# A change to a kernel

A Trainium2 kernel in raw Bass. Each change is traced through the code before it is run; then its result is given, and at the end why.

## The inputs

From the reference program:

~~~python
D_MODEL = 1024
BATCH = 1
SEQ = 512
DEPTH = 2
DEC_BATCH = 8
DEC_SEQ = 4
PAST_LEN = 4096
PAGE_SIZE = 128
MIX_WIDTH = D_MODEL
H_GLA = 4
DV_GLA = (MIX_WIDTH // 2) // H_GLA
DK_GLA = DV_GLA // 2
GATE_RANK = 16
GATE_TEMP = 16.0
H_RET = 4
DK_RET = (MIX_WIDTH // 2) // H_RET
DV_RET = DK_RET
D_FF = ((8 * D_MODEL // 3 + 127) // 128) * 128
CHUNK = 64
ROPE_BASE = 10000.0
EPS = 1e-6
PROJ_SIZES = (H_GLA * DK_GLA, H_GLA * DK_GLA, H_GLA * DV_GLA, H_GLA * DV_GLA, GATE_RANK,
              H_RET * DK_RET, H_RET * DK_RET, H_RET * DV_RET, H_RET * DV_RET)
PROJ_COLS = sum(PROJ_SIZES)
kernel_name = "hymba_gla_retnet_macaron_step"
_drawn_inputs = setup_inputs
def setup_inputs(seed: int = 0) -> dict:
    key = jax.random.key(seed)
    ks = jax.random.split(key, 16)
    f = jnp.float32
    nrm = lambda k, shape, s: jax.random.normal(k, shape, f) * s
    return {
        "x_prompt": nrm(ks[0], (BATCH, SEQ, D_MODEL), 1.0),
        "x_sample": nrm(ks[1], (DEC_BATCH, DEC_SEQ, D_MODEL), 1.0),
        "state_gla": nrm(ks[2], (DEPTH, DEC_BATCH, H_GLA, DK_GLA, DV_GLA), 2.0),
        "state_ret": nrm(ks[3], (DEPTH, DEC_BATCH, H_RET, DK_RET, DV_RET), 2.0),
        "norm_g": 1.0 + nrm(ks[4], (DEPTH, 6, D_MODEL), 0.05),
        "w1_gu": nrm(ks[5], (DEPTH, D_MODEL, 2 * D_FF), D_MODEL ** -0.5),
        "w1_down": nrm(ks[6], (DEPTH, D_FF, D_MODEL), D_FF ** -0.5),
        "w2_gu": nrm(ks[7], (DEPTH, D_MODEL, 2 * D_FF), D_MODEL ** -0.5),
        "w2_down": nrm(ks[8], (DEPTH, D_FF, D_MODEL), D_FF ** -0.5),
        "w_in": nrm(ks[9], (DEPTH, D_MODEL, PROJ_COLS), D_MODEL ** -0.5),
        "w_a2": nrm(ks[10], (DEPTH, GATE_RANK, H_GLA * DK_GLA), GATE_RANK ** -0.5),
        "b_a": nrm(ks[11], (DEPTH, H_GLA * DK_GLA), 0.1),
        "gn_gla": 1.0 + nrm(ks[12], (DEPTH, H_GLA * DV_GLA), 0.05),
        "gn_ret": 1.0 + nrm(ks[13], (DEPTH, H_RET * DV_RET), 0.05),
        "w_out": nrm(ks[14], (DEPTH, MIX_WIDTH, D_MODEL), MIX_WIDTH ** -0.5),
    }
def setup_inputs(seed=0):
    import zlib
    import numpy as np
    out = dict(_drawn_inputs(seed))
    spreads = {}
    factors = {}
    for name, (base, spread) in spreads.items():
        noise = np.random.default_rng([zlib.crc32(name.encode()), seed]).standard_normal(out[name].shape)
        drawn = base * np.exp(spread * noise) if base else spread * noise
        out[name] = __import__('jax').numpy.asarray(drawn.astype(out[name].dtype))
    for name, factor in factors.items():
        out[name] = (out[name] * factor).astype(out[name].dtype)
    return out
~~~

## The kernel

This version passes the check below. Parts that the changes do not touch are left out, as marked.

~~~python
from contextlib import ExitStack
import concourse.bass as bass
from concourse import mybir
F32 = mybir.dt.float32
F32R = mybir.dt.float32r
U8 = mybir.dt.uint8
ALU = mybir.AluOpType
ACT = mybir.ActivationFunctionType
AX = mybir.AxisListType
P = 128
EPS = 1e-6
LN_EXP = "natural_log_exp_and_others"
# ... lines 13 to 16 left out
CH = 128
LEVELS = (64, 32, 16, 8, 4, 2, 1)
PLAIN_GROUPS = 3
TERM_INPUTS = (4, 5, 6, 0, 1, 2, 3)
C_ORDER = ("c11", "u2", "u3", "u4_c22", "c12", "c21")
class Signal:
    def __init__(self, sem, per_layer):
        self.sem, self.per = sem, per_layer
    def at(self, l, i):
        return l * self.per + (i + 1)
def const_layout(HR, T, TS, NS):
    cols, at = {}, 0
    for name, n in (("ident", P), ("ones", P), ("eps", 1), ("k_decay", HR), ("k_decay_s", HR), ("decay_mask_s", HR * TS),
                    ("batch_mask", NS), ("cos", T), ("sin", T), ("decay_mask", HR * CH), ("q_decay", HR * CH),
                    ("scan_keep", T)):
        cols[name] = (at, at + n)
        at += n
    return cols, at
def trunk_kernel(nc, x_prompt, x_sample, state_gla, state_ret, norm_g, w1_gu, w1_down, w2_gu, w2_down,
                 w_in, w_a2, b_a, gn_gla, gn_ret, w_out, consts, masks,
                 y_prompt, y_sample, gla_p, ret_p, gla_s, ret_s, gammas):
    DEPTH, NS, HG, DKG, DV = state_gla.shape
    HR, DKR = state_ret.shape[2:4]
    TP, D = x_prompt.shape[1:]
    DS = x_sample.shape[1]
    TS = NS * DS
    T = TP + TS
    HALF = T // 2
    TA = 2 * CH
    TOK = (slice(0, TA), slice(TA, T))
    KD = D // P
# ... lines 48 to 53 left out
    QT = HG * DKG // P
    NN = norm_g.shape[1]
    DOWN_KT = [(KF + UNITS - 1 - u) // UNITS for u in range(UNITS)]
# ... lines 57 to 81 left out
    TILE0 = 2 * PLAIN_GROUPS
    NPAIR = KF - TILE0
    TH = T // 2
    KH = KD // 2
    NTERM = len(TERM_INPUTS)
    FIRST_HIGH = 4
    LATE = (NTERM - FIRST_HIGH) * KH
# ... lines 89 to 103 left out
    S = NCH
# ... lines 105 to 119 left out
    with ExitStack() as ctx:
        def sb(name, shape, dt=F32):
            return ctx.enter_context(nc.sbuf_tensor(name, shape, dt))
# ... lines 123 to 131 left out
            return out
        x = sb("x", [P, KD, T])
        raw = sb("raw", [P, UNITS, UNIT_KT, P])
        w_hi = sb("w_hi", [P, SPLIT_SLOTS, UNIT_KT // 2, P], F32R)
        w_lo = sb("w_lo", [P, SPLIT_SLOTS, UNIT_KT // 2, P], F32R)
        TAB0 = cc["cos"][0]
        cst = sb("cst", [P, TAB0])
        late_hi, late_lo = overlay(("late_hi", [P, 2, KH, P], F32R), ("late_lo", [P, 3, KH, P], F32R))
        tab = sb("tab", [P, consts.shape[1] - TAB0])
        msk = sb("msk", [P, masks.shape[1]], U8)
        rstd_pre = sb("rstd_pre", [P, T])
        acc = sb("acc", [P, T])
        low_away, = overlay(("low_away", [P, T], F32R))
        sq = sb("sq", [P, 2, T])
        tmp = sb("tmp", [P, 2, T])
        vecs = sb("vecs", [P, NV])
        chunk_decay = sb("chunk_decay", [P, QT, NCH + NS])
        last_hi, = overlay(("last_hi", [P, KH, P], F32R))
# ... lines 150 to 155 stand in the diff
        ret_state, gla_state, v_gla_s, v_split, k_split = overlay(
            ("ret_state", [P, HR, NS, DV], F32), ("gla_state", [P, QT, NS, DV], F32),
            ("v_gla_s", [TS, HG, P], F32), ("v_split", [P, HA, P], F32R),
            ("k_split", [P, HR * P + QT * P], F32R))
        _, v_spread, k_spread = overlay(
            ("ahead_of_spread", [P, (HR + QT) * NS * DV + HG * P], F32), ("v_spread", [P, HA, P], F32),
            ("k_spread", [P, HR + QT, P], F32))
        xb, = overlay(("xb", [P, NTERM, 2, KH, TH], F32R))
        sb("xs_place", [P, 2 * KD * T])
        h_lo, h_hi = overlay(("h_lo", [P, KF, T], F32R), ("h_hi", [P, KF, T], F32R))
        _, t_2 = overlay(("ahead_of_t_2", [P, (LATE + TILE0) * T], F32), ("t_2", [P, KH, TH], F32))
        _, xn = overlay(("ahead_of_xn", [P, (KF + 9) * T], F32), ("xn", [P, 4, KH, TH], F32))
        x_tok, vec_rows, mask_rows = overlay(("x_tok", [P, NCH + 1, D], F32), ("vec_rows", [P, P], F32),
                                             ("mask_rows", [P, masks.shape[1]], F32))
        y_tok, = overlay(("y_tok", [P, NCH + 1, D], F32))
        (qk_a, b_cum, e_buf, k_lvl, _, q_dec, k_dec, v_t, g_t, q_r, k_r, a_gla, a_gla_s, a_ret_s,
         w_a2_sb) = overlay(
            ("qk_a", [P, 2 * QT, T], F32), ("b_cum", [P, QT, T], F32), ("e_buf", [P, QT, T], F32),
            ("k_lvl", [P, QT, T], F32), ("spare", [P, QT, HALF], F32),
            ("q_dec", [P, QT, T], F32),
            ("k_dec", [P, QT, T], F32),
            ("v_t", [P, HA, T], F32),
            ("g_t", [P, HA, T], F32),
            ("q_r", [P, HR, T], F32), ("k_r", [P, HR, T], F32),
            ("a_gla", [P, 2, NCH, 2, CH], F32),
            ("a_gla_s", [TS, 2, 2, TS], F32), ("a_ret_s", [TS, HR, TS], F32),
            ("w_a2_sb", [2 * GR, QT * P], F32))
        v_tok, k_tok, a_ret, s_ret, o_tok, rms, v_ret_s = overlay(
            ("v_tok", [P, 2, HA, P], F32),
# ... lines 185 to 198 left out
        sb("h_place", [P, 2 * KF * T])
# ... lines 200 to 204 left out
        ps = ctx.enter_context(nc.psum_tensor("ps", [P, 8, 512], F32))
        ps_row = ps.rearrange("p b c -> p (b c)")
        def pair(i):
            at = 2 * i * 512 + 512 - TA
            return ps_row[:, at:at + T]
# ... lines 210 to 219 left out
        kept, u_2, u_3 = rstd_pre[:, 0:TH], acc[:, 0:TH], acc[:, TH:T]
# ... lines 221 to 251 left out
        gate_scaled, up_scaled = sig("gate_scaled", 2 * TILE0), sig("up_scaled", 2 * TILE0)
        gate_silu, h_prod = sig("gate_silu", 2 * TILE0), sig("h_prod", 2 * TILE0)
        xn_ready, t_ready = sig("xn_ready", 2 * KD), sig("t_ready", 2 * 4)
        xb_high, xb_ready = sig("xb_high", 2 * NTERM), sig("xb_ready", 2 * NTERM)
# ... lines 256 to 293 left out
        def wait(eng, signal, l, i):
            eng.wait_ge(signal.sem, signal.at(l, i))
# ... lines 296 to 314 left out
        def sum_place(n, i):
            return ps[:, SUM_BANK[min(n, 2)][i], :].rearrange("p (k m) -> p k m", k=KH)
# ... lines 317 to 322 left out
                wait(eng, outer_ready, l, f * len(POOL_LOWS) + POOL_LOWS.index((n, j)))
            else:
                wait(eng, inner_ready, l, f * len(DVE_LOWS) + DVE_LOWS.index((n, j)))
        def wait_sum(eng, l, f, n, i):
            wait(eng, sum_ready, l, (f * NPAIR + n) * 4 + SUM_ORDER[min(n, 2)].index(i))
        def wait_c(eng, l, f, n, which):
            wait(eng, c_ready, l, (f * NPAIR + n) * len(C_ORDER) + C_ORDER.index(which))
        def wait_slot(eng, l, f, n, j):
            if n:
                wait_done(eng, l, f, n - 1, j)
            elif j < SPLIT_SLOTS:
                eng.wait_ge(split_used[j], 2 * plain_end(l, f) + 1)
            elif (l, f) != (0, 0):
                wait_done(eng, l, f - 1, NPAIR - 1, j)
        def term_source(n, j):
            gate, up = 2 * (n % 2), 2 * (n % 2) + 1
            for i, term in SUM_TERM.items():
                if term == j:
                    return sum_place(n, i)
# ... lines 342 to 347 stand in the diff
            eng.wait_ge(sent_away, 16 * ((2 * l + f) * NAWAY + t - AWAY0 + 1))
        def wait_in_tile(eng, l, t):
            wait_unit(eng, l * GROUPS + (WIN + (t - 1) // UNITS), (t - 1) % UNITS)
        def y_buf(q):
            return y_out if q == 1 else y
        held_ends = [sum(DOWN_KT[:u + 1]) * 2 * P for u in HELD_UNITS]
        needs = [min(n for n, end in enumerate(held_ends) if end >= min((k + 1) * T, held_ends[-1])) for k in range(KD)]
        HELD_PLACE = {k: n for k, n in enumerate(needs) if k == 0 or n != needs[k - 1]}
        STATS_BEHIND = {(l, q): (l, q - 1) if q else (l - 1, 2) for l in range(DEPTH) for q in range(3) if l or q}
        def wait_x(eng, l, q, a, k):
            if l == 0 and q == 0:
                eng.wait_ge(x_ready.sem, a * (KP + 1) + k // 2 + 1)
            else:
                eng.wait_ge(x_ready.sem, X0 + (l * 3 + q - 1) * 2 * KP + a * KP + k // 2 + 1)
        THIRD_OWN, LAST_OWN = {2: w_third}, {2: w_third, 3: w_fourth}
        def weight_place(u, half, k0, n, keep, own=None):
            if own is not None:
                return own[:, k0:k0 + n, 0, :], own[:, k0:k0 + n, 1, :]
            if keep:
                at = sum(DOWN_KT[:u]) + k0
                return held[:, at:at + n, 0, :], held[:, at:at + n, 1, :]
# ... lines 369 to 379 left out
        def _(sp):
# ... lines 381 to 392 left out
            def load_next(l, f, n, e, w_gu, w_down):
# ... lines 394 to 396 left out
                elif e == 0:
# ... lines 398 to 401 left out
                if n < NPAIR:
                    col = (TILE0 + n) * P + e * FF
# ... lines 404 to 413 left out
            def fetch(l, f, part):
                wait_done(sp, l, f, NPAIR - 1, part)
                t0, t1 = AWAY0 + part * KH, min(AWAY0 + (part + 1) * KH, AWAY1)
# ... lines 417 to 419 left out
            def ffn(l, f, w_gu, w_down):
# ... lines 421 to 427 left out
                for n in range(NPAIR):
                    load_next(l, f, n + 2, 1, w_gu, w_down)
                    if AWAY0 <= TILE0 + n - 1 < AWAY1:
                        send_away(l, f, TILE0 + n - 1)
# ... lines 432 to 471 left out
        def _(pool):
# ... lines 473 to 475 left out
            def group(g, kts, order=UNIT_ORDER, keep=(), own={}):
                for i, (u, half) in enumerate(order):
# ... lines 478 to 480 left out
                    pool.tensor_tensor(lo, raw[:, u, k0:k0 + n, :], hi.bitcast(F32), ALU.subtract)\
# ... lines 482 to 488 left out
            def mask_queries(l):
# ... lines 490 to 496 left out
                for n, src, dst in ((QT, q_dec, q_gla_s), (HR, q_r, q_ret_s)):
                    for b0, nb in ((0, NS - 1), (NS - 1, 1)):
                        t0, at, step_ = TP + b0 * DS, b0 * (TS + DS), (TS + DS if nb > 1 else DS)
                        scale = q_decay if n == HR else ones[:, 0:n * DS].rearrange("p (h b t) -> p h b t", h=n, b=1)
                        o = pool.tensor_tensor(
                            dst[:, :, at:at + nb * step_].rearrange("p h (b t) -> p h b t", b=nb)[:, :, :, 0:DS],
# ... lines 503 to 505 left out
            def term_low(l, f, n, j):
                wait_high(pool, l, f, n, j)
                pool.tensor_tensor(term_lo[j], term_source(n, j), term_hi[j].bitcast(F32), ALU.subtract)\
                    .then_inc(outer_ready.sem, 1)
            for l in range(DEPTH):
                for f in range(2):
# ... lines 512 to 514 left out
                    for n, j in POOL_LOWS:
                        if j == 6 and n + 1 < NPAIR:
                            wait_sum(pool, l, f, n + 1, 1)
                        elif j == 6:
                            wait(pool, h_ready, l, f * KF + TILE0 + n - 1)
                        elif (n, j) == (1, 0):
                            wait(pool, h_ready, l, f * KF + TILE0 - 1)
# ... lines 522 to 525 left out
                    if f == 0:
                        wait(pool, a_high, l, 0)
                        pool.tensor_tensor(a_w[:, :, GR:2 * GR], a_raw[:, :, :], a_w[:, :, 0:GR].bitcast(F32),
                                           ALU.subtract).then_inc(a_split.sem, 1)
# ... lines 530 to 537 left out
        def _(pe):
# ... lines 539 to 567 left out
                mm.then_inc(pre_sum.sem, 1)
            def up_chunk(g, par):
                for j in range(2):
                    unit(g, 2 * par + j, KD, xs_hi, xs_lo, 0, 4 * par + 2 * j, True, True)
            def late_sums(n, j):
                return [(n, SUM_TERM[i]) for i, bank in SUM_BANK[min(n, 2)].items() if bank == j and SUM_TERM[i] > j]
            def pair_terms(l, f, n):
                i = f * NPAIR + n
                for j, c_ in enumerate(TERM_INPUTS):
                    wait_term(pe, l, f, n, j)
                    if n == 0:
                        wait(pe, xb_ready, l, f * NTERM + j)
                        if j in (0, 4):
                            wait(pe, up_scaled, l, f * TILE0 + TILE0 - 2 + j // 4)
                    elif j == 0:
                        wait(pe, kept_ready, l, i - 1)
                    else:
                        wait_c(pe, l, f, n - 1, ("c11", "u2", "u4_c22", "u3", "c12", "c21")[j - 1])
                    for m, t in late_sums(n, j):
# ... lines 587 to 593 stand in the diff
                for d in (2 * j, 2 * j + 1):
                    for c_ in range(2 * a, 2 * a + 2):
                        at = (d % 2 * 2 + c_ % 2) * P
                        mm = pe.transpose(ps[:, TURN_BANKS[a][j], at:at + P], x_tok[:, c_, d * P:(d + 1) * P], ident)
                mm.then_inc(x_turned, 1)
            def turn_others():
                pe.wait_ge(sample_loaded, 16)
                pe.wait_ge(vec_ready, 1)
                for d in range(KD):
                    mm = pe.transpose(ps[:, 1, d * TS:(d + 1) * TS], x_tok[0:TS, NCH, d * P:(d + 1) * P], ident[0:TS, 0:TS])
                mm.then_inc(x_turned, 1)
                for c_ in range(NCH // 2, NCH):
                    pe.wait_ge(x_loaded[c_], 16)
                pe.wait_ge(x_ready.sem, KP)
                for j in range(KP):
                    turn_inputs(j, 1)
            def first_three(l, q, g0):
                for a in range(2):
                    for half, k0, n in half_units(KD):
# ... lines 613 to 635 left out
            def ffn(l, f):
# ... lines 637 to 639 left out
                elif l == 0:
# ... lines 641 to 644 left out
                for i in range(1, PLAIN_GROUPS):
                    for par in range(2):
                        wait(pe, up_scaled, l, f * TILE0 + 2 * i + par - 2)
# ... lines 648 to 651 left out
                def wait_h(k):
                    if not AWAY0 <= k < AWAY1:
                        wait(pe, h_ready, l, f * KF + k)
                    elif (k - AWAY0) % KH == 0:
                        pe.wait_ge(fetched[(k - AWAY0) // KH], 16 * (2 * l + f + 1))
# ... lines 657 to 727 left out
            def level_scores(l, n):
# ... lines 729 to 734 left out
                for c_ in range(NCH):
                    for hh in range(QT):
                        at = (c_ * QT + hh) * (CH // 2)
                        for p in range(2):
                            rows = slice(p * DKG, (p + 1) * DKG)
                            mm = pe.matmul(ps[:, 4 + 2 * (n % 2) + p, at:at + CH // 2],
# ... lines 741 to 761 left out
            def turn(l, c_):
# ... lines 763 to 767 left out
                elif c_ == 1:
                    wait(pe, o_normed, l, 0)
                elif c_ == 2:
# ... lines 771 to 794 left out
            def scores(l, c_):
# ... lines 796 to 811 left out
                for h in range(HG):
                    q, p = h // 2, h % 2
                    at = (HR + q) * P + p * DKG
                    mm = pe.matmul(ps[p * DKG:(p + 1) * DKG, b0 + 3, (QT + q) * DV:(QT + q + 1) * DV],
                                   k_tok[:, at:at + DKG], v_tok[:, c_ % 2, h, :], start=True, stop=True)
# ... lines 817 to 899 left out
            def step(l, kind, c_):
                if kind == "turn":
                    turn(l, c_)
                elif kind == "scores":
# ... lines 904 to 1031 left out
        def _(act):
            def pre_high(l, q, a, k):
                wait_x(act, l, q, a, k)
                act.activation(xs_hi[:, k, TOK[a]], x[:, k, TOK[a]], ACT.Copy, scale=gain(l, 2 * q, k))\
# ... lines 1036 to 1045 left out
            def split_high(g, u, kts, halves_of=(0, 1), keep=False, own=None):
                for half in halves_of:
# ... lines 1048 to 1053 left out
                    act.activation(hi, raw[:, u, k0:k0 + n, :], ACT.Copy).then_inc(hi_split, 1)
# ... lines 1055 to 1061 left out
            def pre_norm(l, q, first=0):
# ... lines 1063 to 1073 left out
                    split_high(g, 2, FULL_KT, own=w_third)
                for k in range(KD):
                    pre_high(l, q, 1, k)
                    if k % 4 == 3:
                        pre_square(l, q, k // 2 - 1)
                        pre_square(l, q, k // 2)
                split_high(g, 3, FULL_KT)
                if q != 1:
                    split_high(g + 1, 0, FULL_KT)
                if q == 0:
                    act.dma_start(a_raw[:, :, :], w_in[l, :, A_LO:A_LO + GR].rearrange("(k p) m -> p k m", p=P))\
                        .then_inc(a_loaded, 16)
                elif q == 1:
                    for i in range(2):
                        act.dma_start(w_a2_sb[i * GR:(i + 1) * GR, :], w_a2[l]).then_inc(w_a2_loaded, 16)
                wait(act, pre_sum, l, q)
                for cols, place in STATS_PLACE:
                    o = act.activation(rstd_pre[:, cols], place, ACT.Ln, bias=eps, scale=1.0 / D)
                o.then_inc(pre_log.sem, 1)
# ... lines 1093 to 1102 stand in the diff
                    wait_pair(act, l, f, n, 2 * (n % 2))
                elif j == 6:
                    wait_pair(act, l, f, n, 2 * (n % 2) + 1)
                else:
                    wait_sum(act, l, f, n, 3 if j == 4 else 4)
                wait_slot(act, l, f, n, j)
                act.activation(term_hi[j], term_source(n, j), ACT.Copy).then_inc(term_high.sem, 1)
            def xb_split(l, f, c_):
                if c_ in (4, 5):
                    wait(act, xn_ready, l, f * KD + (KH - 1 if c_ == 4 else KD - 1))
# ... lines 1113 to 1121 stand in the diff
                    wait_c(act, l, f, n - 1, "u2")
                else:
                    wait(act, up_scaled, l, f * TILE0 + TILE0 - 1)
                act.activation(kept, ps[:, 0, 0:TH], ACT.Copy).then_inc(kept_ready.sem, 1)
            def silu_pair(l, f, n):
                wait_c(act, l, f, n, "c12")
                act.activation(tmp[:, 0, :], tmp[:, 0, :], ACT.Silu).then_inc(pair_silu.sem, 1)
            def pair_high(l, f, n):
                wait(act, h_made, l, f * NPAIR + n)
                act.activation(h_hi[:, TILE0 + n, :], tmp[:, 1, :], ACT.Copy).then_inc(hh_ready.sem, 1)
            def down_split(l, f, u, half):
                wait_done(act, l, f, NPAIR - 1, split_slot(u, half))
                split_high(l * GROUPS + DOWN[f], u, DOWN_KT, (half,))
            def pair_window(l, f, n):
                more = n + 1 < NPAIR
                if n:
                    term_split(l, f, n, 6)
# ... lines 1139 to 1145 stand in the diff
                    plain_tile(l, f, TILE0 - 1)
                    xb_split(l, f, 2)
                    plain_high(l, f, TILE0 - 1)
                    xb_split(l, f, 3)
                if more:
                    for j in range(6):
                        term_split(l, f, n + 1, j)
                else:
                    for u, half in UNIT_ORDER[0:4]:
                        down_split(l, f, u, half)
                silu_pair(l, f, n)
            def up(l, f):
                act.preload_act_table(ACT.Silu)
                g = l * GROUPS + UP[f]
# ... lines 1160 to 1173 stand in the diff
                    pair_window(l, f, n)
                pair_high(l, f, NPAIR - 1)
                for u in (2, 3):
                    split_high(l * GROUPS + DOWN[f], u, DOWN_KT)
            def first_units(l, q, units):
                if q == 2 and l == DEPTH - 1:
                    return
                g = first_group(l + q // 2, (q + 1) % 3)
                for u, half in units:
                    split_high(g, u, FULL_KT, (half,))
            def split_before(l, q, g0, m):
                if q != 1:
                    split_high(g0 + m + 1, 0, DOWN_KT, keep=(m + 2 == KD))
                    split_high(g0 + m + 1, 1, DOWN_KT, (0,), keep=(m + 2 == KD))
                elif m + 2 == KD - 1:
                    split_high(g0 + (m + 2) // UNITS, (m + 2) % UNITS, FULL_KT, (0,), own=w_fourth)
            def split_behind(l, q, g0, m):
                if q != 1:
                    split_high(g0 + m + 1, 1, DOWN_KT, (1,), keep=(m + 2 == KD))
                    split_high(g0 + m + 1, 2, DOWN_KT, keep=(m + 2 == KD))
                    split_high(g0 + m + 1, 3, DOWN_KT)
                elif m + 2 < KD - 1:
                    split_high(g0 + (m + 2) // UNITS, (m + 2) % UNITS, FULL_KT, own=w_third if m + 2 == KD - 2 else None)
                elif m + 2 < KD:
                    split_high(g0 + (m + 2) // UNITS, (m + 2) % UNITS, FULL_KT, (1,), own=w_fourth)
            def evict(l, q, m, cols=slice(0, T)):
# ... lines 1200 to 1203 left out
                act.activation(y_buf(q)[:, m, cols], tile, ACT.Copy, scale=post_gain(l, q, m))\
                    .then_inc(y_read.sem, 1)
            def post_norm(l, q, g0, last_unit, after_tile=None):
                if q != 1:
                    act.preload_act_table_set(LN_EXP)
                if q == 0:
                    act.wait_ge(a_loaded, l * 16 + 16)
                    act.activation(a_w[:, :, 0:GR], a_raw[:, :, :], ACT.Copy).then_inc(a_high.sem, 1)
# ... lines 1212 to 1251 left out
            def swap_halves(l, t):
# ... lines 1253 to 1257 left out
                act.activation(tmp[0:hd, 1, :], src[hd:2 * hd, :], ACT.Copy)
                act.activation(tmp[hd:2 * hd, 1, :], src[0:hd, :], ACT.Copy).then_inc(swapped.sem, 1)
            def act_step(l, kind, c_):
                n, b0 = 2 if c_ == S else HA, BANK0[c_]
                if kind == "turn":
# ... lines 1263 to 1267 left out
                    for i in range(2):
                        act.activation(v_tok[:, c_ % 2, 4 * i:4 * i + 4, :],
                                       ps[:, b0 + i, :].rearrange("p (h v) -> p h v", v=DV), ACT.Copy)
                    act.activation(k_tok[:, KR:KR + KG], ps[:, b0 + 3, 0:KG], ACT.Copy).then_inc(v_tok_ready.sem, 1)
                elif kind == "squares":
# ... lines 1273 to 1279 left out
                elif kind == "root":
# ... lines 1281 to 1288 left out
            def copy_first(l):
                wait(act, o_turned, l, 0)
                for a in range(2):
                    o = act.activation(v_t[:, 4 * a:4 * a + 4, 0:CH],
                                       ps[:, BACK_BANKS[0][a], :].rearrange("p (h t) -> p h t", t=CH), ACT.Copy)
                o.then_inc(first_copied.sem, 1)
            def take_sample(l, part):
                wait(act, turned, l, S + part)
                bank = ps[:, BANK0[S] + part, :].rearrange("p (h v) -> p h v", v=DV)
                act.activation((v_gla_s, v_ret_s)[part][:, :, :], bank[0:TS], ACT.Copy)
                act.activation(v_split[:, HG * part:HG * part + HG, :], bank, ACT.Copy).then_inc(v_high.sem, 1)
            def take_sample_keys(l):
                act.activation(k_split[:, KR:KR + KG], ps[:, BANK0[S] + 3, 0:KG], ACT.Copy)
                wait(act, k_decayed, l, 0)
                act.activation(k_split[:, 0:KR], tmp[:, 0, 0:KR], ACT.Copy).then_inc(k_high.sem, 1)
# ... lines 1304 to 1311 left out
            def high_outputs(l, part):
# ... lines 1313 to 1315 left out
                for h in range(HA):
                    act.activation(o_hi[:, h, CONV[part]], v_t[:, h, CONV[part]], ACT.Copy, scale=head_gain(l, h))\
# ... lines 1318 to 1321 left out
            def store_sample_state(l, i):
# ... lines 1323 to 1327 left out
                elif h % 2:
# ... lines 1329 to 1339 left out
            act.activation(vecs[:, :], ps[:, 0, 0:NV], ACT.Copy).then_inc(vec_ready, 1)
            act.wait_ge(vec_ready, 1)
            for l in range(DEPTH):
                for n in (1, 5):
                    g = vecs[:, (l * NN + n) * KD:(l * NN + n + 1) * KD]
                    act.activation(g, g, ACT.Copy, scale=0.5).then_inc(vec_ready, 1)
# ... lines 1346 to 1412 left out
            for n, (chunks, half) in enumerate(((range(0, 2), 0), (range(0, 2), 1), (range(2, 4), 0))):
                act.wait_ge(y_turned, n + 1)
                for c_ in chunks:
                    act.activation(y_tok[:, c_, half * W:(half + 1) * W], ps[:, 2 * c_ + half, :], ACT.Copy)\
                        .then_inc(y_copied, 1)
            act.wait_ge(y_turned, 5)
            act.activation(y_tok[0:TS, NCH, 0:W], ps[0:TS, 0, :], ACT.Copy).then_inc(y_copied, 1)
            act.wait_ge(states_stored, DEPTH * STATE_DMAS)
        @block.vector
        def _(dve):
            def pre_low(l, q, a, k):
                wait(dve, xh_ready, l, (2 * q + a) * KD + k)
                dve.scalar_tensor_tensor(out=xs_lo[:, k, TOK[a]], in0=x[:, k, TOK[a]], scalar=gain(l, 2 * q, k),
                                         in1=xs_hi[:, k, TOK[a]].bitcast(F32), op0=ALU.mult, op1=ALU.subtract)\
# ... lines 1427 to 1430 left out
                    if ready is not None:
                        wait(dve, xsq_ready, l, q * KP + ready)
                    if step is not None:
                        wait(dve, xsq_step, l, q * KP + step)
                    dve.tensor_tensor(x_sq[:, to:to + size, :], x_sq[:, to:to + size, :], x_sq[:, frm:frm + size, :], ALU.add)\
                       .then_inc(xsq_step.sem, 1)
            def plain_scale(l, f, t):
                u = 2 * (t % 2) + 1
                wait(dve, pre_ready, l, 2 * f)
                wait_unit(dve, l * GROUPS + UP[f] + t // 2, u)
                dve.tensor_tensor(tmp[:, 0, :], pair(u - 1), rstd_pre[:, :], ALU.mult).then_inc(gate_scaled.sem, 1)
                dve.tensor_tensor(tmp[:, 1, :], pair(u), rstd_pre[:, :], ALU.mult).then_inc(up_scaled.sem, 1)
            def plain_product(l, f, t):
                wait(dve, gate_silu, l, f * TILE0 + t)
                wait(dve, up_scaled, l, f * TILE0 + t)
                dve.tensor_tensor(tmp[:, 0, :], tmp[:, 0, :], tmp[:, 1, :], ALU.mult).then_inc(h_prod.sem, 1)
            def plain_low(l, f, t):
                wait(dve, hh_ready, l, f * KF + t)
# ... lines 1449 to 1456 stand in the diff
                                             in1=rstd_pre[:, :].rearrange("p (h t) -> p h t", h=2),
                                             op0=ALU.mult, op1=ALU.mult).then_inc(xn_ready.sem, 1)
# ... lines 1459 to 1465 stand in the diff
                    wait(dve, xn_ready, l, f * KD + KD - 1)
                    wait(dve, xb_ready, l, f * NTERM)
                    o = dve.tensor_tensor(xn[:, 0], xn[:, 1], xn[:, 0], ALU.subtract)
                elif i == 2:
                    wait(dve, t_ready, l, f * 4)
                    o = dve.tensor_tensor(t_2[:, :, :], xn[:, 3], xn[:, 0], ALU.subtract)
                elif i == 3:
                    o = dve.tensor_tensor(xn[:, 1], xn[:, 3], xn[:, 1], ALU.subtract)
                else:
                    wait(dve, t_ready, l, f * 4 + 1)
                    wait(dve, xb_ready, l, f * NTERM + 1)
                    o = dve.tensor_tensor(xn[:, 2], xn[:, 2], t_2[:, :, :], ALU.subtract)
                o.then_inc(t_ready.sem, 1)
            def wait_place_read(l, f, n, i):
                if n == 0 or (n, i) == (1, 1):
                    wait(dve, up_scaled, l, f * TILE0 + TILE0 - 2 + n)
                elif n == 1:
                    wait_c(dve, l, f, 0, {3: "u4_c22", 2: "u2", 4: "u3"}[i])
                elif i == 3:
                    wait_term(dve, l, f, n - 1, 4)
                elif i == 2:
# ... lines 1487 to 1489 left out
            def term_sum(l, f, n, i):
# ... lines 1491 to 1494 left out
                a11, a12, a21, a22 = raw[:, gate, 0:KH, :], raw[:, gate, KH:KD, :], raw[:, up_, 0:KH, :], raw[:, up_, KH:KD, :]
                if i == 1:
                    o = dve.tensor_tensor(sum_place(n, 1), a21, a22, ALU.add)
                elif i == 2:
                    wait_sum(dve, l, f, n, 1)
                    o = dve.tensor_tensor(sum_place(n, 2), sum_place(n, 1), a11, ALU.subtract)
                elif i == 3:
                    o = dve.tensor_tensor(sum_place(n, 3), a11, a21, ALU.subtract)
                else:
                    wait_sum(dve, l, f, n, 2)
                    o = dve.tensor_tensor(sum_place(n, 4), a12, sum_place(n, 2), ALU.subtract)
                o.then_inc(sum_ready.sem, 1)
            def term_low(l, f, n, j):
                wait_high(dve, l, f, n, j)
                dve.tensor_tensor(term_lo[j], term_source(n, j), term_hi[j].bitcast(F32), ALU.subtract)\
                   .then_inc(inner_ready.sem, 1)
            def take_c(l, f, n, which):
                wait_done(dve, l, f, n, {"c11": 1, "u2": 2, "u3": 4, "u4_c22": 3, "c12": 5, "c21": 6}[which])
                if which == "c11":
                    wait(dve, kept_ready, l, f * NPAIR + n)
                    o = dve.tensor_tensor(tmp[:, 0, 0:TH], ps[:, 1, 0:TH], kept, ALU.add)
                elif which == "u2":
                    o = dve.tensor_tensor(u_2, ps[:, 2, 0:TH], kept, ALU.add)
                elif which == "u3":
                    wait_c(dve, l, f, n, "u2")
                    o = dve.tensor_tensor(u_3, ps[:, 4, 0:TH], u_2, ALU.add)
                elif which == "u4_c22":
                    wait_c(dve, l, f, n, "u3")
                    o = dve.tensor_tensor(tmp[:, :, TH:T], ps[:, 3:4, 0:TH].broadcast_to([P, 2, TH]),
                                          acc[:, :].rearrange("p (u t) -> p u t", u=2), ALU.add)
                elif which == "c12":
                    wait_c(dve, l, f, n, "u4_c22")
                    o = dve.tensor_tensor(tmp[:, 0, TH:T], ps[:, 5, 0:TH], tmp[:, 0, TH:T], ALU.add)
                else:
                    o = dve.tensor_tensor(tmp[:, 1, 0:TH], ps[:, 6, 0:TH], u_3, ALU.add)
# ... lines 1530 to 1534 left out
            def pair_low(l, f, n):
                t = TILE0 + n
# ... lines 1537 to 1546 left out
                dve.tensor_tensor(place, tmp[:, 1, :], h_hi[:, t, :].bitcast(F32), ALU.subtract).then_inc(h_ready.sem, 1)
            def pair_window(l, f, n):
                more = n + 1 < NPAIR
                if n:
                    take_c(l, f, n - 1, "c21")
                    pair_product(l, f, n - 1)
                    if more:
                        term_sum(l, f, n + 1, 3)
                    pair_low(l, f, n - 1)
                    take_c(l, f, n, "c11")
                    if more:
                        term_sum(l, f, n + 1, 1)
                        term_sum(l, f, n + 1, 2)
                    take_c(l, f, n, "u2")
                    if more:
                        term_sum(l, f, n + 1, 4)
                        term_low(l, f, n + 1, 2)
                        term_low(l, f, n + 1, 3)
                    take_c(l, f, n, "u3")
                    take_c(l, f, n, "u4_c22")
                    if more:
                        term_low(l, f, n + 1, 4)
                    take_c(l, f, n, "c12")
                    if more:
# ... lines 1571 to 1577 stand in the diff
                    xb_low(l, f, 5)
                    term_sum(l, f, 1, 1)
                    xb_low(l, f, 6)
                    plain_low(l, f, TILE0 - 1)
                    take_c(l, f, n, "c11")
                    take_c(l, f, n, "u2")
                    term_sum(l, f, 1, 2)
                    take_c(l, f, n, "u3")
                    term_sum(l, f, 1, 4)
                    take_c(l, f, n, "u4_c22")
                    term_sum(l, f, 1, 3)
                    take_c(l, f, n, "c12")
# ... lines 1590 to 1604 stand in the diff
                    term_low(l, f, 0, j)
                for n in range(NPAIR):
                    pair_window(l, f, n)
                take_c(l, f, NPAIR - 1, "c21")
                pair_product(l, f, NPAIR - 1)
                pair_low(l, f, NPAIR - 1)
            def add_squares(l, q, m):
                if m == 0 or m == KD - 1:
                    return
                wait(dve, y_sq, l, Y_AT[q] + m)
                if m > 1:
                    wait(dve, acc_step, l, q * (KD - 2) + m - 2)
                cols = TOK[0] if q == 1 and m == KD - 2 else slice(0, T)
                dve.tensor_tensor(acc[:, cols], sq[:, 0, :] if m == 1 else acc[:, cols], sq[:, m % 2, cols], ALU.add)\
                   .then_inc(acc_step.sem, 1)
            def residual(l, q, pre=None):
                def wait_place(k):
                    if k in HELD_PLACE:
                        wait(dve, held_used, l, q // 2 * len(HELD_UNITS) + HELD_PLACE[k])
# ... lines 1624 to 1672 left out
            def exponents(l, s):
# ... lines 1674 to 1676 left out
                if s == "k":
                    for t0, w, m in ((0, TP, CH), (TP, TS, DS)):
                        b = b_cum[:, :, t0:t0 + w].rearrange("p q (n m) -> p q n m", m=m)
                        e = e_buf[:, :, t0:t0 + w].rearrange("p q (n m) -> p q n m", m=m)
                        o = dve.tensor_tensor(e, b[:, :, :, m - 1:m].broadcast_to([P, QT, w // m, m]), b, ALU.subtract)
# ... lines 1682 to 1687 left out
                dve.tensor_tensor(e[:, :, :, 0, :], ref, b[:, :, :, 0, :], ALU.subtract)
                dve.tensor_tensor(e[:, :, :, 1, :], b[:, :, :, 1, :], ref, ALU.subtract).then_inc(diff_ready.sem, 1)
            def products(l, s):
# ... lines 1691 to 1697 left out
                elif s == "k":
# ... lines 1699 to 1710 left out
            def take_scores(l, n):
# ... lines 1712 to 1715 left out
                for p in range(2):
# ... lines 1717 to 1732 left out
                    elif n == NL:
# ... lines 1734 to 1751 left out
            def low_values(l, part):
                wait(dve, v_high, l, part)
                low, heads = slice(P // 2, P), slice(HG * part, HG * part + HG)
                dve.tensor_tensor(v_split[low, heads, :], ps[low, BANK0[S] + part, :].rearrange("p (h v) -> p h v", v=DV),
                                  v_split[low, heads, :].bitcast(F32), ALU.subtract).then_inc(v_low.sem, 1)
            def low_keys(l):
                wait(dve, k_high, l, 0)
                for at in (TS, 3 * TS):
                    low = slice(at, at + TS)
                    dve.tensor_tensor(k_split[low, 0:KR], tmp[low, 0, 0:KR], k_split[low, 0:KR].bitcast(F32), ALU.subtract)
                    o = dve.tensor_tensor(k_split[low, KR:KR + KG], ps[low, BANK0[S] + 3, 0:KG],
                                          k_split[low, KR:KR + KG].bitcast(F32), ALU.subtract)
# ... lines 1764 to 1849 left out
            def low_outputs(l, part):
                for h in range(HA):
                    wait(dve, oh_ready, l, part * HA + h)
                    dve.scalar_tensor_tensor(out=o_lo[:, h, CONV[part]], in0=v_t[:, h, CONV[part]], scalar=head_gain(l, h),
                                             in1=o_hi[:, h, CONV[part]].bitcast(F32), op0=ALU.mult, op1=ALU.subtract)\
                       .then_inc(ol_ready.sem, 1)
            def mask_values(l, i):
# ... lines 1857 to 1859 left out
                elif i == 0:
# ... lines 1861 to 1880 left out
            def dve_step(l, kind, c_):
                if kind == "turn":
                    turn_keys(l, c_)
                elif kind == "scores":
                    decay_scores(l, c_)
                elif kind == "state":
                    update_states(l, c_)
                elif kind == "squares":
                    sum_squares(l, c_)
                elif kind == "root":
# ... lines 1891 to 1919 left out
            for l in range(DEPTH):
# ... lines 1921 to 1924 left out
                for t in IN_ORDER:
# ... lines 1926 to 1946 left out
                    if t == SCAN_SLOT:
# ... lines 1948 to 1950 left out
                        dve.tensor_tensor(k_lvl[:, :, :], k_lvl[:, :, :], e_buf[:, :, :], ALU.subtract)\
# ... lines 1952 to 2020 left out
def _tables(np, HR, DKR, TP, NS, DS):
    TS = NS * DS
# ... lines 2023 to 2042 left out
    j = np.arange(TS)
    put("k_decay_s", np.stack([g ** (DS - 1 - j % DS) for g in gam], 1))
    d = j[None, :] - j[:, None]
    same = j[None, :] // DS == j[:, None] // DS
    put("decay_mask_s", np.stack([np.where(same & (d >= 0), g ** np.maximum(d, 0), 0.0) for g in gam], 1))
    keep = np.ones((P, T))
    keep[:, 0:TP:CH] = 0.0
    keep[:, TP::DS] = 0.0
    put("scan_keep", keep)
    put("batch_mask", (j[:, None] // DS == np.arange(NS)[None, :]).astype(np.float32))
    put("eps", np.full((P, 1), EPS))
    parts = []
    t = np.arange(CH // 2)
    for m in LEVELS:
        parts.append((i[:, None] // (2 * m) == t[None, :] // m) & (i[:, None] % (2 * m) < m))
    parts.append(np.eye(CH, dtype=bool))
    return tab, np.concatenate(parts, 1).astype(np.float32), [float(g) for g in gam]
def kernel(**inputs):
    import numpy as _np
# ... lines 2062 to 2068 stand in the diff
    HR, DKR = given["state_ret"].shape[2:4]
    B, TP, D = given["x_prompt"].shape
    DS = given["x_sample"].shape[1]
    given["consts"], given["masks"], gammas = _tables(_np, HR, DKR, TP, NS, DS)
    for name, a in given.items():
        arrays[f"in_{name}_dram"] = a
        args.append(nc.dram_tensor(f"in_{name}_dram", a.shape, _mybir.dt.from_np(a.dtype), kind="ExternalInput").ap())
    outs = [(B, TP, D), (NS, DS, D), (DEPTH, B, HG, DKG, DV), (DEPTH, B, HR, DKR, DV),
            (DEPTH, NS, HG, DKG, DV), (DEPTH, NS, HR, DKR, DV)]
    for i, shape in enumerate(outs):
        args.append(nc.dram_tensor(f"out_{i}_dram", shape, F32, kind="ExternalOutput").ap())
    trunk_kernel(nc, *args, gammas)
    r = _run(nc, [arrays], core_ids=[0])
    return tuple(r.results[0][f"out_{i}_dram"] for i in range(len(outs)))
~~~

## The check

Each version is built for the chip and then run in the instruction-level simulator with its race detector on. The run must end, and the outputs must be finite and agree with the reference within bounds. A version can fail by a data race, a semaphore race, a deadlock, NaN or inf, wrong values, a read of memory that it has not written, or a refusal by the build. The simulator fills memory that was never written with NaN and refuses most reads of bytes that still belong to an earlier tile.

## Change 1, to the kernel above

~~~diff
--- before.py
+++ after.py
@@ -150,6 +150,7 @@
         s_gla = sb("s_gla", [P, 2, 2, QT, DV])
         a_raw = sb("a_raw", [P, KD, GR])
         a_w = sb("a_w", [P, KD, 2 * GR], F32R)
+        xb_own = sb("xb_own", [P, 2, KH, TH], F32R)
         xs_hi, xs_lo = overlay(("xs_hi", [P, KD, T], F32R), ("xs_lo", [P, KD, T], F32R))
         y, = overlay(("y", [P, KD, T], F32))
         _, held = overlay(("ahead_of_held", [P, KD * T], F32), ("held", [P, HELD, 2, P], F32R))
@@ -342,6 +343,8 @@
             return {0: raw[:, gate, 0:KH, :], 1: raw[:, gate, KH:KD, :], 6: raw[:, up, KH:KD, :]}[j]
         def low_place(t):
             return h_lo[:, (t + LATE) % KF, :]
+        def xb_part(c_, part):
+            return xb_own[:, part] if c_ == 0 else xb[:, c_, part]
         def xb_source(c_):
             return t_2[:, :, :] if c_ == 6 else xn[:, {0: 0, 1: 1, 2: 3, 3: 2, 4: 0, 5: 2}[c_], :, :]
         def wait_away(eng, l, f, t):
@@ -587,7 +590,7 @@
                         wait_term(pe, l, f, m, t)
                     for k in range(KH):
                         for m, (w, part) in enumerate(((term_hi, 0), (term_hi, 1), (term_lo, 0))):
-                            mm = pe.matmul(ps[:, j, 0:TH], w[j][:, k, :], xb[:, c_, part, k, :],
+                            mm = pe.matmul(ps[:, j, 0:TH], w[j][:, k, :], xb_part(c_, part)[:, k, :],
                                            start=(k == 0 and m == 0), stop=(k == KH - 1 and m == 2))
                     mm.then_inc(term_done.sem, 1)
             def turn_inputs(j, a):
@@ -1093,10 +1096,10 @@
                 wait(act, pre_log, l, q)
                 act.activation(rstd_pre[:, :], rstd_pre[:, :], ACT.Exp, scale=-0.5).then_inc(pre_ready.sem, 1)
             def plain_tile(l, f, t):
-                wait(act, gate_scaled, l, f * TILE0 + t)
+                act.wait_ge(gate_scaled.sem, gate_scaled.at(l, f * TILE0 + t))
                 act.activation(tmp[:, 0, :], tmp[:, 0, :], ACT.Silu).then_inc(gate_silu.sem, 1)
             def plain_high(l, f, t):
-                wait(act, h_prod, l, f * TILE0 + t)
+                act.wait_ge(h_prod.sem, h_prod.at(l, f * TILE0 + t))
                 act.activation(h_hi[:, t, :], tmp[:, 0, :], ACT.Copy).then_inc(hh_ready.sem, 1)
             def term_split(l, f, n, j):
                 if j in (0, 1):
@@ -1113,9 +1116,9 @@
                 else:
                     if c_ != 2:
                         wait(act, t_ready, l, f * 4 + {6: 2, 0: 1, 1: 3, 3: 4}[c_] - 1)
-                    if c_ != 6:
+                    if c_ not in (0, 6):
                         act.wait_ge(split_used[SPLIT_SLOTS - 1], 2 * plain_end(l, f) + 1)
-                act.activation(xb[:, c_, 0], xb_source(c_), ACT.Copy).then_inc(xb_high.sem, 1)
+                act.activation(xb_part(c_, 0), xb_source(c_), ACT.Copy).then_inc(xb_high.sem, 1)
             def keep(l, f, n):
                 wait_done(act, l, f, n, 0)
                 if n:
@@ -1139,7 +1142,6 @@
                     pair_high(l, f, n - 1)
                     keep(l, f, n)
                 else:
-                    xb_split(l, f, 0)
                     term_split(l, f, 0, 3)
                     keep(l, f, n)
                     xb_split(l, f, 1)
@@ -1160,14 +1162,15 @@
                 for t in range(TILE0 - 1):
                     plain_tile(l, f, t)
                     plain_high(l, f, t)
-                    if t == 2:
-                        xb_split(l, f, 4)
-                        xb_split(l, f, 5)
-                    elif t == 3:
-                        xb_split(l, f, 6)
                     if t < TILE0 - 2:
                         for u in ((1,) if t == 0 else (2 * (t % 2), 2 * (t % 2) + 1)):
                             split_high(g + t // 2 + 1, u, FULL_KT)
+                    if t == 1:
+                        xb_split(l, f, 4)
+                        xb_split(l, f, 5)
+                    elif t == 2:
+                        xb_split(l, f, 6)
+                        xb_split(l, f, 0)
                 for j in (4, 6, 0, 1, 5, 2):
                     term_split(l, f, 0, j)
                 for n in range(NPAIR):
@@ -1449,8 +1452,8 @@
                 dve.tensor_tensor(low_place(t), tmp[:, 0, :], h_hi[:, t, :].bitcast(F32), ALU.subtract)\
                    .then_inc(h_ready.sem, 1)
                 wait(dve, h_ready, l, f * KF + t)
-            def norm_inputs(l, f):
-                for k in range(KD):
+            def norm_inputs(l, f, *ks):
+                for k in ks:
                     half = slice(2 * (k // KH), 2 * (k // KH) + 2)
                     dve.scalar_tensor_tensor(out=xn[:, half, k % KH, :], in0=x[:, k, :].rearrange("p (h t) -> p h t", h=2),
                                              scalar=gain(l, 4 * f, k),
@@ -1459,7 +1462,7 @@
             def xb_low(l, f, i):
                 c_ = TERM_INPUTS[i]
                 wait(dve, xb_high, l, f * NTERM + i)
-                dve.tensor_tensor(xb[:, c_, 1], xb_source(c_), xb[:, c_, 0].bitcast(F32), ALU.subtract)\
+                dve.tensor_tensor(xb_part(c_, 1), xb_source(c_), xb_part(c_, 0).bitcast(F32), ALU.subtract)\
                    .then_inc(xb_ready.sem, 1)
             def input_sum(l, f, i):
                 if i == 1:
@@ -1571,7 +1574,6 @@
                         term_low(l, f, n + 1, 5)
                 else:
                     plain_scale(l, f, TILE0 - 1)
-                    xb_low(l, f, 3)
                     term_low(l, f, 0, 3)
                     xb_low(l, f, 4)
                     plain_product(l, f, TILE0 - 1)
@@ -1590,15 +1592,34 @@
                     for j in (2, 3, 4, 5):
                         term_low(l, f, 1, j)
             def up(l, f):
-                behind = {1: lambda: norm_inputs(l, f),
-                          2: lambda: (xb_low(l, f, 0), xb_low(l, f, 1), input_sum(l, f, 1), input_sum(l, f, 2)),
-                          3: lambda: (xb_low(l, f, 2), input_sum(l, f, 3), input_sum(l, f, 4))}
-                for t in range(TILE0 - 1):
-                    plain_scale(l, f, t)
-                    plain_product(l, f, t)
-                    plain_low(l, f, t)
-                    if t in behind:
-                        behind[t]()
+                plain_scale(l, f, 0)
+                norm_inputs(l, f, 0)
+                plain_product(l, f, 0)
+                norm_inputs(l, f, 1)
+                plain_low(l, f, 0)
+                plain_scale(l, f, 1)
+                norm_inputs(l, f, 2)
+                plain_product(l, f, 1)
+                norm_inputs(l, f, 3)
+                plain_low(l, f, 1)
+                norm_inputs(l, f, 4, 5, 6, 7)
+                plain_scale(l, f, 2)
+                xb_low(l, f, 0)
+                plain_product(l, f, 2)
+                xb_low(l, f, 1)
+                plain_low(l, f, 2)
+                input_sum(l, f, 1)
+                input_sum(l, f, 2)
+                plain_scale(l, f, 3)
+                xb_low(l, f, 2)
+                plain_product(l, f, 3)
+                xb_low(l, f, 3)
+                plain_low(l, f, 3)
+                input_sum(l, f, 3)
+                input_sum(l, f, 4)
+                plain_scale(l, f, 4)
+                plain_product(l, f, 4)
+                plain_low(l, f, 4)
                 for i in SUM_ORDER[0]:
                     term_sum(l, f, 0, i)
                 for j in (4, 6, 5, 2):
@@ -2062,7 +2083,7 @@
     import concourse.bacc as _bacc
     from concourse import mybir as _mybir
     from concourse.bass_utils import run_bass_kernel_spmd as _run
-    nc = _bacc.Bacc("TRN2", target_bir_lowering=False, num_devices=1)
+    nc = _bacc.Bacc("TRN2", target_bir_lowering=False, num_devices=1, dynamic_dma_scratch_size=1024)
     arrays, args = {}, []
     given = {name: _np.ascontiguousarray(inputs[name]) for name in _INS}
     DEPTH, NS, HG, DKG, DV = given["state_gla"].shape
~~~

### Trace

1. The hunks, in diff order.
   - `xb_own = sb("xb_own", [P, 2, KH, TH], F32R)`: a new SBUF tensor placed between `a_w` and the overlay of `xs_hi`.
   - `xb_part(c_, part)`: `xb_own` for input 0, `xb` otherwise. The PE matmul, `xb_split` and `xb_low` now use it.
   - `plain_tile` and `plain_high`: `wait` written out as `act.wait_ge`.
   - `xb_split`: input 0 no longer waits on `split_used[SPLIT_SLOTS - 1]`.
   - ACT `pair_window` and `up`: input 0 moves to t == 2, inputs 4 and 5 to t == 1, input 6 to t == 2, all behind the weight splits.
   - `norm_inputs` takes its k values as arguments.
   - DVE `pair_window` drops `xb_low(l, f, 3)`; DVE `up` is unrolled with a new interleave.
   - `dynamic_dma_scratch_size=1024`.

2. Sizes. D = 1024 gives KD = 8 and KH = 4. T = 512 + 32 = 544, so TH = 272. D_FF = 2816, so KF = 22. TILE0 = 6, NTERM = 7, LATE = 3·4 = 12. `xb_own` takes 2·4·272·4 = 8704 bytes per partition. The Trainium skill puts usable SBUF at 224 KiB less 16 KiB of descriptor scratch, about 208 KiB. The old version fitted there, so the new total is at most about 221,700. With 1024 bytes of scratch the limit is about 229376 − 1024 = 228352, which leaves about 6,600 or more. The printed DMAs are issued from SP and ACT (HWDGE), which the skill says keeps no descriptor ring in SBUF. Whether a Pool DMA exists in the left-out lines cannot be seen.

3. Does the new allocation disturb an overlay? It stands before `xs_hi, xs_lo = overlay(...)`. From that overlay to `sb("xs_place", ...)` and `sb("h_place", ...)` no line changes. In units of T words, `xb` is 28 long: 16 in `xs_place`, 12 in `h_place`. `last_hi` precedes `s_gla` and has 512 words against 1024. The layout still holds.

4. Operands. `xb_own[:, part]` is [P, 4, 272], the same shape as `xb[:, c_, part]`, and F32R as before; `[:, k, :]` gives the [P, 272] moving operand. Part 0 is written by `xb_split`, part 1 by `xb_low(…, 3)`, since TERM_INPUTS[3] = 0. PE reads both under the same helper after `wait(pe, xb_ready, l, f * NTERM + j)` with j = 3. No reader of input 0 under the old name is printed: all three uses were renamed.

5. Was the removed `split_used` wait protecting something else? Old input 0 lay in units 0 to 3 of `xs_place`, over `xs_hi`, which PE reads during the plain tiles. `xb_own` overlaps no overlay, so that reason is gone. Inputs 1, 2 and 3 still execute `act.wait_ge(split_used[SPLIT_SLOTS - 1], ...)`. The next ACT work in the window, `term_split(l, f, 0, 3)`, calls `wait_slot` for itself, so it does not borrow the removed wait.

6. Signal order. `xb_high` counts i = 0..6 as inputs 4, 5, 6, 0, 1, 2, 3. ACT now issues 4, 5 at t = 1; 6, 0 at t = 2; then 1, 2, 3 in window 0. DVE issues `xb_low` 0, 1 around tile 2; 2, 3 around tile 3; 4, 5, 6 in window 0. Each index is signalled once and in order. `norm_inputs` covers 0, 1, 2, 3 and 4 to 7: eight increments in order.

7. Deadlock walk, l = 0, f = 0. DVE: scale 0, norm 0, product 0, norm 1, low 0, scale 1, norm 2, product 1, norm 3, low 1, norms 4 to 7. The norms wait on nothing. ACT at t = 1 does tile 1, high 1, splits units 2 and 3 of g + 1, then needs `xn_ready` 3 and 7; both come without further ACT work. Group g + 1 needs `up_scaled` 0 and 1 on PE, both posted by then.
   DVE: scale 2, `xb_low` 0 (posted by ACT t = 1), product 2. ACT tile 2 waits only on scale 2, so product 2 is reached; high 2 then feeds low 2. Sums 1 and 2 post `t_ready` indices 0 and 1. ACT, after high 2 and the g + 2 splits, needs exactly index 1 for input 6 and 0 for input 0.
   DVE: scale 3 waits on unit 3 of g + 1, already split at t = 1. `xb_low` 2 and 3 have their `xb_high` from ACT t = 2, ahead of tile 3. Sums 3 and 4 follow low 3, then tile 4. ACT asks for `t_ready` 2 and 3 only in window 0. No cycle appears.

8. Does `input_sum(1)` overwrite `xn[:, 0]` while input 4 is read? It waits for `xb_ready` at f·7, which is `xb_low` 0, itself behind ACT's read through `xb_high`. `input_sum(4)` overwrites `xn[:, 2]` behind `xb_ready` f·7 + 1, the last read of input 5. Input 0 then reads the new `xn[:, 0]` after `t_ready` 0, and nothing rewrites that part before the pair tiles. Sum 3 changes only `xn[:, 1]`, which had only DVE readers until then. `xb_low` 2 reads `t_2` after `xb_high` index 2, itself behind `t_ready` 1.

9. `tmp`: do the interleaved operations break the plain pipeline? `norm_inputs` and `xb_low` do not touch `tmp`. Each scale still follows the preceding low, which waits for `hh_ready`, posted by ACT's read of `tmp[:, 0, :]`. Product still waits for `gate_silu` and `up_scaled`. Within a tile no hazard is added.

10. `xn` is written earlier, now right after scale 0. It occupies units 31 to 39 of `h_place`: `h_hi` tiles 9 to 16, and `q_r`, `k_r` in the mixer. Plain `h_hi` tiles use 22 to 27, plain lows 12 to 17, `t_2` 18 to 20, so live data of this phase is clear. Old PE readers precede the new up group in PE order, and the skill states that MATMULs complete in program order. `plain_scale(l, f, 0)` waits for `pre_ready` and for unit 1 of that group, hence those reads are over. Left-out state stores out of `h_place` cannot be followed; the moved interval contained no wait on them.

11. Earlier `xb` 4 and 5 land in units 0 to 7 of `h_place`, `xb` 6 in 8 to 11. ACT reaches them behind `xn_ready` or `t_ready`, which DVE posts after the same unit wait, so the older PE reads are covered too. For `xb_own`, the last of the previous readers are the pair matmuls of the earlier FFN, covered by that chain.

12. `kept` aliases `rstd_pre`. `keep` at n = 0 waits for `up_scaled` index 5, after every norm on DVE. Removing `xb_low(3)` from window 0 leaves `term_low(0, 3)` with its own `wait_high`. The written-out `wait_ge` forms equal `wait`.

13. Weighing. No fault follows from the printed lines. The riskiest new access is ACT's early write of `xb_own[:, 0]` from `xn[:, 0]`, closed by `wait(act, t_ready, l, f * 4 + {6: 2, 0: 1, 1: 3, 3: 4}[c_] - 1)`, with the PE side closed by `wait(pe, xb_ready, l, f * NTERM + j)`. What remains is the smaller scratch and the left-out overlays. The forecast is that the version passes.

Verdict before the run: it passes the check (chance of passing: 86 in 100).

### Result

The version passed the check.

## Why change 1 passed

A near version failed with a data race:

~~~text
RaceCondition: Single-core race (core 0)
WRITE(xb_own) without proper synchronization with prior op READ(xs_hi) which is PE instruction #440, but this WRITE is only synchronized with PE instructions through #435.
Prior Instruction I-2922 :  PE Matmult out=[dt.float32@ps_set+256:[[4096, 128], [1, 256]]] in=[dt.float32r@xs_hi_set:[[4352, 128], [1, 256]], dt.float32r@w_lo_set:[[2048, 128], [1, 128]]] start_tensor_calc=False stop_tensor_calc=False tile_size=(128, 128) tile_position=(0, 0) 
[cut]
~~~

From that version to this one:

~~~diff
--- before.py
+++ after.py
@@ -151,4 +151,5 @@
         a_raw = sb("a_raw", [P, KD, GR])
         a_w = sb("a_w", [P, KD, 2 * GR], F32R)
+        xb_own = sb("xb_own", [P, 2, KH, TH], F32R)
         xs_hi, xs_lo = overlay(("xs_hi", [P, KD, T], F32R), ("xs_lo", [P, KD, T], F32R))
         y, = overlay(("y", [P, KD, T], F32))
@@ -162,5 +163,4 @@
             ("k_spread", [P, HR + QT, P], F32))
         xb, = overlay(("xb", [P, NTERM, 2, KH, TH], F32R))
-        xb_own = sb("xb_own", [P, 2, KH, TH], F32R)
         sb("xs_place", [P, 2 * KD * T])
         h_lo, h_hi = overlay(("h_lo", [P, KF, T], F32R), ("h_hi", [P, KF, T], F32R))
~~~

The easiest place to break was the address of `xb_own`. Input 0 no longer executes `act.wait_ge(split_used[SPLIT_SLOTS - 1], ...)`, because of `if c_ not in (0, 6):`, and its split moves up to t == 2, while PE still multiplies from `xs_hi`. That is sound only if `xb_own` shares no bytes with `xs_hi`.

The line that keeps it right is `xb_own = sb("xb_own", ...)` standing before `xs_hi, xs_lo = overlay(...)`. The overlay body is left out, but the names suggest that overlays take addresses at the current point without reserving them, and the next `sb` calls, `xs_place` and `h_place`, reserve the bytes.

The near version put `xb_own` after those overlays and before `sb("xs_place", ...)`, so likely on the first bytes of `xs_hi`. The message agrees: WRITE(xb_own) against READ(xs_hi) by PE instruction #440, with synchronization only through #435. The part of it shown names both tensors but not the writing instruction; that is likely `xb_split(l, f, 0)` on ACT.

The deciding rule, that a write must be ordered behind earlier reads of the same bytes, comes from the message; the placement comes from the code. With its own bytes, the buffer needs only the older pair matmuls finished, and `t_ready` with the chain behind it covers that. No chip run is shown.

The trace in hindsight. The forecast was right, by the real cause: step 5, "`xb_own` overlaps no overlay", resting on step 3. Step 13 ranks the `t_ready` line as closing the riskiest access; the near run shows placement was the sharper risk.

False: step 10, "units 31 to 39", is 31 to 38, since 4·4·272 = 4352 = 8·544; "`t_2` 18 to 20" is 18 and 19. Its other ranges count inclusively, and the conclusion stands. Step 2, "The printed DMAs are issued from SP and ACT": the `dma_start` calls printed are ACT's.

Steps 3 and 5 rest on the left-out overlay body. The pass settles the doubts over the smaller scratch and the left-out stores for the build and simulator only.

To carry over. When a buffer is moved out of an overlaid region so that a wait can be dropped, check that its allocation stands outside the span between the overlay calls and the `sb` that reserves their bytes, since there it can land on the very tensor the dropped wait guarded.
